# A change to a kernel

A Trainium2 kernel in Tile for eight cores. Each change is traced through the code before it is run; then its result is given, and at the end why.

## The inputs

From the reference program:

~~~python
D_MODEL = 1024
BATCH = 1
SEQ = 1024
DEPTH = 2
CHUNK = 64
Q_BLOCK = 128
N_A_LAYERS = DEPTH // 2
N_B_LAYERS = DEPTH - N_A_LAYERS
HEAD_DIM = 64
FOX_HEADS = D_MODEL // HEAD_DIM
DIFF_HEADS = D_MODEL // (2 * HEAD_DIM)
DIFF_V_DIM = 2 * HEAD_DIM
D_FF = 2816
CONV_WIDTH = 3
ROPE_THETA = 10000.0
LN_EPS = 1e-5
RMS_EPS = 1e-5
DN_ALPHA = (2 * DEPTH) ** 0.25
DN_BETA = (8 * DEPTH) ** -0.25
kernel_name = 'yoco_fox_diffattn_convffn_deepnorm'
_drawn_inputs = setup_float32
def setup_float32(seed: int = 0) -> dict:
    key = jax.random.key(0)
    ks = jax.random.split(key, 20)
    d = D_MODEL
    f32 = jnp.float32
    nrm = lambda k, shape, sc: jax.random.normal(k, shape, f32) * sc
    return {
        'x': jax.random.normal(ks[0], (BATCH, SEQ, d), f32),
        'a_w_in': nrm(ks[1], (N_A_LAYERS, d, 3 * d + FOX_HEADS), d ** -0.5),
        'a_b_f': jax.random.uniform(ks[2], (N_A_LAYERS, FOX_HEADS), f32, 1.0, 6.0),
        'a_w_out': nrm(ks[3], (N_A_LAYERS, d, d), DN_BETA * d ** -0.5),
        'kv_w': nrm(ks[4], (d, 2 * DIFF_HEADS * HEAD_DIM + DIFF_HEADS * DIFF_V_DIM), d ** -0.5),
        'b_w_q': nrm(ks[5], (N_B_LAYERS, d, 2 * DIFF_HEADS * HEAD_DIM), d ** -0.5),
        'b_lambda': nrm(ks[6], (N_B_LAYERS, 4, HEAD_DIM), 0.1),
        'b_subln_g': 1.0 + nrm(ks[7], (N_B_LAYERS, DIFF_V_DIM), 0.02),
        'b_w_out': nrm(ks[8], (N_B_LAYERS, DIFF_HEADS * DIFF_V_DIM, d), DN_BETA * d ** -0.5),
        'ffn_w_in': nrm(ks[9], (DEPTH, d, 2 * D_FF), d ** -0.5),
        'ffn_conv_w': nrm(ks[10], (DEPTH, CONV_WIDTH, 2 * D_FF), CONV_WIDTH ** -0.5),
        'ffn_conv_b': nrm(ks[11], (DEPTH, 2 * D_FF), 0.02),
        'ffn_w_out': nrm(ks[12], (DEPTH, D_FF, d), DN_BETA * D_FF ** -0.5),
        'ln_attn_g': 1.0 + nrm(ks[13], (DEPTH, d), 0.02),
        'ln_attn_b': nrm(ks[14], (DEPTH, d), 0.02),
        'ln_ffn_g': 1.0 + nrm(ks[15], (DEPTH, d), 0.02),
        'ln_ffn_b': nrm(ks[16], (DEPTH, d), 0.02),
    }
def setup_float32(seed=0):
    import zlib
    import numpy as np
    out = dict(_drawn_inputs(seed))
    spreads = {}
    factors = {'b_subln_g': 8.0, 'ffn_conv_b': 5.87}
    for name, (base, spread) in spreads.items():
        noise = np.random.default_rng([zlib.crc32(name.encode()), seed]).standard_normal(out[name].shape)
        drawn = base * np.exp(spread * noise) if base else spread * noise
        out[name] = __import__('jax').numpy.asarray(drawn.astype(out[name].dtype))
    for name, factor in factors.items():
        out[name] = (out[name] * factor).astype(out[name].dtype)
    return out
def setup_inputs():
    return {k: jnp.asarray(v).astype(jnp.bfloat16) for k, v in setup_float32(0).items()}
~~~

## The kernel

This version passes the check below.

~~~python
import math
import numpy as np
import ml_dtypes
import concourse.tile as tile
import concourse.bass as bass
from concourse import mybir
BF = mybir.dt.bfloat16
F32 = mybir.dt.float32
A = mybir.AluOpType
AF = mybir.ActivationFunctionType
AX = mybir.AxisListType
G = [list(range(8))]
ALPHA = 4.0 ** 0.25
LINIT = 0.8 - 0.6 * math.exp(-0.3)
NEG = -1e30
bf = ml_dtypes.bfloat16
def input_shard_spec():
    return {}
def _consts():
    I = np.eye(128, dtype=np.float32)
    q = np.arange(128)
    mA = np.where(q[None, :] > q[:, None], NEG, 0.0)
    mD = np.where((q[:, None] < 64) & (q[None, :] >= 64), NEG, 0.0)
    rot = np.zeros((128, 128), np.float32)
    for b in (0, 64):
        for d in range(32):
            rot[b + d + 32, b + d] = -1.0
            rot[b + d, b + d + 32] = 1.0
    selA = np.zeros((128, 64), np.float32)
    selB = np.zeros((128, 64), np.float32)
    for t in range(64):
        selA[t, t] = ALPHA
        selB[64 + t, t] = ALPHA
    inv = 1.0 / (10000.0 ** (np.arange(0, 64, 2, dtype=np.float32) / 64))
    ang = np.arange(1024, dtype=np.float32)[None, :] * inv[q % 32][:, None]
    cb = np.concatenate([I, ALPHA * I, mA, mA.T, mD, mD.T, rot, selA, selB, np.cos(ang), np.sin(ang)], axis=1).astype(bf)
    tri = (q[:, None] <= q[None, :]).astype(np.float32)
    ones = np.ones((128, 128), np.float32)
    pm = np.where((q[:, None] % 64) == (q[None, :] % 64), 0.5, 0.0).astype(np.float32)
    cf = np.concatenate([tri, ones, pm], axis=1).astype(np.float32)
    return cb, cf
def kernel(tc, ins, outs):
    nc = tc.nc
    PS = bass.MemoryType.PSUM
    cb_np, cf_np = _consts()
    cb_d = nc.inline_tensor(cb_np, name="cbf")
    cf_d = nc.inline_tensor(cf_np, name="cf32")
    pid = nc.sync.partition_id()
    class Ordered:
        def __init__(self, e):
            self.e = e
        def __getattr__(self, n):
            f = getattr(self.e, n)
            def w(*a, **k):
                return tc.keep_in_program_order(f(*a, **k))
            return w
    V, S = nc.vector, nc.scalar
    T, P, SP = Ordered(nc.tensor), Ordered(nc.gpsimd), Ordered(nc.sync)
    mm = T.matmul
    import contextlib
    st = contextlib.ExitStack()
    with st:
        cp = st.enter_context(tc.tile_pool(name="const", bufs=1))
        wp = st.enter_context(tc.tile_pool(name="wts", bufs=1))
        ap_ = st.enter_context(tc.tile_pool(name="act", bufs=1))
        tp = st.enter_context(tc.tile_pool(name="tmp", bufs=2))
        ps_a = st.enter_context(tc.tile_pool(name="ps_a", bufs=4, space=PS))
        ps_t = st.enter_context(tc.tile_pool(name="ps_t", bufs=2, space=PS))
        ps_y = st.enter_context(tc.tile_pool(name="ps_y", bufs=1, space=PS))
        DI = mybir.DependencyInfo
        SYNC, NOSYNC = mybir.DependencyClass.Sync, mybir.DependencyClass.NoSync
        def dep(frm, to, cls):
            tc.add_manual_dep(frm.ins, to.ins.name, DI(cls, mybir.DependencyReason.DATA), reason="order")
        bulk = []
        def bload(out, in_):
            i = SP.dma_start(out, in_)
            d = 3 if len(bulk) < 42 else 2
            if len(bulk) >= d:
                dep(i, bulk[-d], SYNC)
            bulk.append(i)
        def acc():
            return ps_a.tile([128, 512], F32, name="acc")
        def ytile(h):
            return ps_y.tile([128, 512], F32, name=f"y{h}")
        def misc(shape, dt):
            return ps_t.tile(shape, dt, name="misc")
        cb = cp.tile([128, 1024 + 2048], BF, name="cb")
        SP.dma_start(cb[:, 0:128], cb_d[:, 0:128])
        ident = cb[:, 0:128]
        identa = cb[:, 128:256]
        mA, mAT, mD, mDT, rot = (cb[:, 256 + 128 * i:384 + 128 * i] for i in range(5))
        sel = (cb[:, 896:960], cb[:, 960:1024])
        cosT = cb[:, 1024:2048]
        sinT = cb[:, 2048:3072]
        cf = cp.tile([128, 384], F32, name="cf")
        tri, ones, pm = cf[:, 0:128], cf[:, 128:256], cf[:, 256:384]
        xs, xb = [], []
        def load_x(j):
            if j % 3 == 0:
                xb.append(wp.tile([128, 3, 1024], BF, name=f"wfo{j // 3}"))
            t = xb[j // 3][:, j % 3, :]
            SP.dma_start(t, ins["x"][0, 128 * j:128 * j + 128, :])
            xs.append(t)
        for j in range(4):
            load_x(j)
        w_in = wp.tile([128, 8, 386], BF, name="w_in")
        wv = ins["a_w_in"][0].rearrange("(k p) n -> p k n", p=128)
        wf0 = cp.tile([128, 8, 2], BF, name="wf0")
        SP.dma_start(wf0[:], wv[:, :, bass.ds(pid * 2 + 3072, 2)])
        bf0 = cp.tile([128, 2], BF, name="bf0")
        SP.dma_start(bf0[:], ins["a_b_f"][0:1, bass.ds(pid * 2, 2)].to_broadcast([128, 2]))
        for i in (2, 1, 0):
            SP.dma_start(w_in[:, :, 128 * i:128 * i + 128], wv[:, :, bass.ds(pid * 128 + 1024 * i, 128)])
            if i == 2:
                SP.dma_start(cf[:], cf_d[:, :])
            if i == 0:
                SP.dma_start(cb[:, 128:1024], cb_d[:, 128:1024])
            if i == 0:
                for j in range(4, 8):
                    load_x(j)
        lnr = cp.tile([48, 128], BF, name="lnr")
        cvr = cp.tile([4, 2, 2, 352], BF, name="cvr")
        lamb = cp.tile([128, 4, 64], BF, name="lamb")
        subg = cp.tile([128, 1], BF, name="subg")
        xown = cp.tile([128, 1024], BF, name="xown")
        w_o = {}
        def load_wo(l):
            w_o[l] = wp.tile([128, 8, 1024], BF, name="w_o")
            nm = ("a_w_out", "b_w_out")[l]
            for kk in range(8):
                bload(w_o[l][:, kk, :], ins[nm][0, 128 * kk:128 * kk + 128, :])
        for h in range(2):
            bload(xown[64 * h:64 * h + 64, :], ins["x"][0, bass.ds(pid * 64 + 512 * h, 64), :])
        for i, (nm, l) in enumerate((("ln_attn_g", 0), ("ln_attn_b", 0), ("ln_ffn_g", 0), ("ln_ffn_b", 0), ("ln_attn_g", 1), ("ln_attn_b", 1))):
            SP.dma_start(lnr[8 * i:8 * i + 8, :], ins[nm][l].rearrange("(b p) -> b p", p=128))
        load_wo(0)
        for l in range(2):
            for gv in range(2):
                SP.dma_start(cvr[0:3, l, gv, :], ins["ffn_conv_w"][l, :, bass.ds(pid * 352 + 2816 * gv, 352)])
                SP.dma_start(cvr[3:4, l, gv, :], ins["ffn_conv_b"][l:l + 1, bass.ds(pid * 352 + 2816 * gv, 352)])
        SP.dma_start(lamb[:], ins["b_lambda"][0:1].to_broadcast([128, 4, 64]))
        SP.dma_start(subg[:], ins["b_subln_g"][0].rearrange("(p o) -> p o", o=1))
        wfi = {}
        def load_wfi(l):
            t = wp.tile([128, 8, 2, 352], BF, name="wfi")
            v = ins["ffn_w_in"][l].rearrange("(k p) n -> p k n", p=128)
            for gv in range(2):
                for kk in range(0, 8, 2):
                    bload(t[:, kk:kk + 2, gv, :], v[:, kk:kk + 2, bass.ds(pid * 352 + 2816 * gv, 352)])
            wfi[l] = t
        wfo = {}
        def load_wfo(l):
            r = []
            for c in range(8):
                t = wp.tile([128, 3, 1024], BF, name=f"wfo{c}")
                base = ins["ffn_w_out"][l, 352 * c:352 * c + 352, :]
                bload(t[:, 0, :], base[0:128, :])
                bload(t[:, 1, :], base[128:256, :])
                bload(t[0:96, 2, :], base[256:352, :])
                r.append(t)
            wfo[l] = r
        load_wfi(0)
        w_kq_ = []
        def load_kq():
            w_kq = wp.tile([128, 8, 386], BF, name="w_in")
            w_kq_.append(w_kq)
            qv = ins["b_w_q"][0].rearrange("(k p) n -> p k n", p=128)
            kv = ins["kv_w"].rearrange("(k p) n -> p k n", p=128)
            for c in range(2):
                bload(w_kq[:, :, 64 * c:64 * c + 64], qv[:, :, bass.ds(pid * 64 + 512 * c, 64)])
                bload(w_kq[:, :, 128 + 64 * c:192 + 64 * c], kv[:, :, bass.ds(pid * 64 + 512 * c, 64)])
            for k in range(0, 8, 4):
                bload(w_kq[:, k:k + 4, 256:384], kv[:, k:k + 4, bass.ds(pid * 128 + 1024, 128)])
            bload(cb[:, 1024:2048], cb_d[:, 1024:2048])
            bload(cb[:, 2048:3072], cb_d[:, 2048:3072])
        mhalf = cp.tile([128, 4], F32, name="mhalf")
        V.memset(mhalf[:], -0.5)
        epsv = cp.tile([128, 2], F32, name="epsv")
        V.memset(epsv[:, 0:1], 0.0)
        V.memset(epsv[:, 1:2], 1e-5)
        lnT = cp.tile([128, 48], F32, name="lnT")
        lnTb = cp.tile([128, 48], BF, name="lnTb")
        cvT = cp.tile([128, 2, 2, 3, 4], F32, name="cvT")
        lam = cp.tile([128, 1], F32, name="lam")
        subs = cp.tile([128, 1], F32, name="subs")
        def setup_late():
            t = misc([128, 48], BF)
            T.transpose(t[:], lnr[:], ident[0:48, 0:48])
            V.tensor_copy(lnT[:], t[:])
            V.tensor_copy(lnTb[:], t[:])
            t = misc([128, 2, 2, 3, 4], BF)
            for l in range(2):
                for gv in range(2):
                    for c in range(3):
                        n = 96 if c == 2 else 128
                        T.transpose(t[0:n, l, gv, c, :], cvr[:, l, gv, 128 * c:128 * c + n], ident[0:4, 0:4])
            for gv in range(2):
                f = 0.5 if gv else 1.0
                V.tensor_scalar(cvT[:, :, gv, 0:2, :], t[:, :, gv, 0:2, :], f, None, op0=A.mult)
                V.tensor_scalar(cvT[0:96, :, gv, 2, :], t[0:96, :, gv, 2, :], f, None, op0=A.mult)
            pr = tp.tile([128, 2, 64], F32, name="lpr", bufs=1)
            V.tensor_tensor(pr[:], lamb[:, 0:4:2, :], lamb[:, 1:4:2, :], op=A.mult)
            sm = tp.tile([128, 2], F32, name="lsm", bufs=1)
            V.tensor_reduce(sm[:], pr[:], axis=AX.X, op=A.add)
            ex = tp.tile([128, 2], F32, name="lex", bufs=1)
            S.activation(ex[:], sm[:], AF.Exp)
            V.tensor_scalar(lam[:], ex[:, 1:2], ex[:, 0:1], -LINIT, op0=A.subtract, op1=A.add)
            V.tensor_scalar(subs[:], subg[:], 1.0 - LINIT, None, op0=A.mult)
        XT = [ap_.tile([128, 8, 8, 64], BF, name=f"XT{h}") for h in range(2)]
        IX = [2 * (kk // 4) + kk % 2 + 4 * (kk % 4 // 2) for kk in range(8)]
        KO = [0, 1, 4, 5, 2, 3, 6, 7]
        Qa = [[ap_.tile([128, 512], BF, name=f"Qa{c}{h}") for h in range(2)] for c in range(2)]
        Ka = [[ap_.tile([128, 512], BF, name=f"Ka{c}{h}") for h in range(2)] for c in range(2)]
        Va = [ap_.tile([128, 2, 65], BF, name=f"Va{j}") for j in range(8)]
        Qd = [[ap_.tile([128, 512], BF, name=f"Qd{c}{h}") for h in range(2)] for c in range(2)]
        Kd = [[ap_.tile([128, 512], BF, name=f"Kd{c}{h}") for h in range(2)] for c in range(2)]
        Vd = [ap_.tile([128, 129], BF, name=f"Vd{j}") for j in range(8)]
        U32 = mybir.dt.float32
        one2 = float(np.array([0x3f803f80], np.uint32).view(np.float32)[0])
        def setone(t_ap):
            P.memset(t_ap.bitcast(U32), one2)
        bfb = cp.tile([128, 2], BF, name="bfb")
        for i in range(2):
            P.tensor_copy(w_in[:, :, 256 + 128 + i], wf0[:, :, 1 - i])
            P.tensor_copy(bfb[:, i:i + 1], bf0[:, 1 - i:2 - i])
        cpad = [ap_.tile([128, 4, 2, 64], BF, name=f"cpad{h}") for h in range(2)]
        mpad = [ap_.tile([128, 4, 2, 64], BF, name=f"mpad{h}") for h in range(2)]
        dpad = [ap_.tile([128, 4, 2, 64], BF, name=f"dpad{h}") for h in range(2)]
        for h in range(2):
            V.memset(cpad[h][:].bitcast(U32), 0.0)
            V.memset(mpad[h][:].bitcast(U32), 0.0)
        for h in range(2):
            setone(Qa[0][h][64:96, :])
            setone(Ka[0][h][96:128, :])
            setone(Qa[1][h][0:32, :])
            setone(Ka[1][h][32:64, :])
            P.memset(Qa[1][h][32:64, :].bitcast(U32), 0.0)
        for j in range(8):
            P.memset(Va[j][:, :, 64:65], 1.0)
        for h in range(2):
            P.memset(dpad[h][:].bitcast(U32), 0.0)
        for h in range(2):
            setone(Kd[0][h][64:96, :])
            setone(Kd[1][h][0:64, :])
        for j in range(8):
            P.memset(Vd[j][:, 128:129], 1.0)
        hs = [ap_.tile([128, 3, 512], BF, name=f"hs{h}") for h in range(2)]
        for h in range(2):
            P.memset(hs[h][96:128, 2, :], 0.0)
        cp_flip = [0]
        def evac(out, in_):
            cp_flip[0] ^= 1
            if cp_flip[0]:
                S.copy(out, in_)
            else:
                V.tensor_copy(out, in_)
        class Sched:
            def __init__(self):
                self.clk, self.ev = [12.0, 0.0, 0.0, 0.0], {}
            def set(self, name, lat, dma=0.0):
                t = max(self.clk[0:3])
                if dma:
                    t = max(t + 0.9, self.clk[3]) + dma
                    self.clk[3] = t
                self.ev[name] = t + lat
            def run(self, streams):
                alive = [[g, 0.0, None, (0, 0.0)] for g in streams]
                while alive:
                    best = None
                    for s_ in alive:
                        t = s_[1]
                        if s_[2] is not None:
                            if s_[2] not in self.ev:
                                continue
                            t = max(t, self.ev[s_[2]])
                        t = max(t, self.clk[0])
                        key = (t, s_[3])
                        if best is None or key < best[2]:
                            best = (t, s_, key)
                    assert best is not None, "no stage can run"
                    t, s_, _ = best
                    self.clk[0] = t
                    s_[2] = None
                    try:
                        r = next(s_[0])
                    except StopIteration:
                        alive.remove(s_)
                        continue
                    if isinstance(r, str):
                        s_[2] = r
                        continue
                    if isinstance(r, int):
                        s_[3] = (r, self.clk[0])
                        continue
                    pe, dve, act, lat = r
                    self.clk[0] += pe
                    end = self.clk[0]
                    for i, c in ((1, dve), (2, act)):
                        if c:
                            self.clk[i] = max(self.clk[i], self.clk[0]) + c
                            end = max(end, self.clk[i] if lat is not None else self.clk[i] - 2.0)
                    s_[1] = end + (lat or 0.0)
        sch = Sched()
        zt = cp.tile([128, 64], BF, name="zt")
        V.memset(zt[:].bitcast(U32), 0.0)
        def warm(n):
            if n > 0:
                b = acc()
                for i in range(n):
                    mm(b[0:64, :].rearrange("p (a b) -> p a b", a=8), lhsT=zt[:], rhs=zt[:].unsqueeze(1).to_broadcast([128, 8, 64]), start=True, stop=True)
        warm(9)
        done = {}
        def finished(what, fn):
            done[what] = done.get(what, 0) + 1
            if done[what] == 2:
                fn()
        def x_stage(h):
            for jj in range(4):
                j = 4 * h + jj
                t = misc([128, 8, 128], BF)
                for kk in range(8):
                    T.transpose(t[:, IX[kk], :], xs[j][:, 128 * kk:128 * kk + 128], ident)
                o = XT[h][:, :, 2 * jj:2 * jj + 2, :].rearrange("p k r t -> p k (r t)")
                if jj % 2 or h:
                    S.copy(o, t[:])
                    yield 0.6, 0, 0.9, None
                else:
                    V.tensor_copy(o, t[:])
                    yield 0.6, 0.6, 0, None
        def rhs(h, kk):
            return XT[h][:, IX[kk]].rearrange("p r t -> p (r t)")
        def lhs(h, jj, kk):
            return XT[h][:, IX[kk], 2 * jj:2 * jj + 2, :].rearrange("p r t -> p (r t)")
        lsum = ap_.tile([128, 8, 2], F32, name="lsum")
        pre = ap_.tile([128, 8, 2], F32, name="pre")
        V.memset(pre[:, 0, :], 0.0)
        def flat(t):
            return t.rearrange("p a b -> p (a b)")
        def qkv_stage(h):
            z = tp.tile([128, 4, 2], F32, name=f"fz{h}", bufs=1)
            for jj in range(4):
                a = acc()
                j = 4 * h + jj
                for kk in range(8):
                    mm(a[:, 0:130], lhsT=lhs(h, jj, kk), rhs=w_in[:, kk, 256:386], start=(kk == 0), stop=(kk == 7))
                V.tensor_tensor(z[:, jj, :], a[:, 128:130], bfb[:], op=A.add)
                S.copy(Va[j][:, :, 0:64], a[:, 0:128].rearrange("p (c d) -> p c d", c=2))
                yield 0.55, 0.1, 0.2, None
            ls = lsum[:, 4 * h:4 * h + 4, :]
            S.activation(ls, z[:], AF.Softplus, scale=-1.0)
            yield 0, 0, 1.5 - 1.2 * h, None
            sch.set(f"sp{h}", 0)
            bk = acc()
            def proj(b, m):
                for kk in range(8):
                    mm(b[:], lhsT=w_in[:, kk, 128 * m:128 * m + 128], rhs=rhs(h, kk), start=(kk == 0), stop=(kk == 7))
                    if kk == 3:
                        yield 1.05, 0, 0, None
            yield from proj(bk, 1)
            for i in range(4 - h):
                V.tensor_tensor(pre[:, 4 * h + i + 1, :], pre[:, 4 * h + i, :], ls[:, i, :], op=A.add)
            for c in range(2):
                sl = slice(64 * c, 64 * c + 64)
                S.copy(Ka[c][h][sl, :], bk[sl, :])
            yield 1.05, 0.4, 1.0, None
            bq = acc()
            for kk in range(8):
                mm(bq[:], lhsT=w_in[:, kk, 0:128], rhs=rhs(h, kk), start=(kk == 0), stop=(kk == 7))
                if kk == 4:
                    c_ps = misc([128, 4, 2], F32)
                    mm(c_ps[:], lhsT=tri, rhs=ls, start=True, stop=False)
                    mm(c_ps[:], lhsT=ones, rhs=pre[:, 4 * h:4 * h + 4, :], start=False, stop=True)
                    r1 = tp.tile([128, 4, 2], F32, name=f"cr1{h}", bufs=1)
                    V.tensor_copy(cpad[h][:, :, :, 0], c_ps[:])
                    V.tensor_tensor(r1[:], c_ps[:], cpad[h][:, :, :, 0], op=A.subtract)
                    V.tensor_copy(cpad[h][:, :, :, 1], r1[:])
                    V.tensor_tensor(cpad[h][:, :, :, 2], r1[:], cpad[h][:, :, :, 1], op=A.subtract)
            for c in range(2):
                sl = slice(64 * c, 64 * c + 64)
                S.mul(Qa[c][h][sl, :], bq[sl, :], 0.125)
            yield 2.1, 0.3, 1.0, None
            if h == 0:
                sch.set("xb", 0.0)
            t = misc([128, 4, 128], BF)
            for j in range(4):
                T.transpose(t[:, j, :], flat(cpad[h][:, j]), ident)
            V.tensor_copy(Ka[0][h][64:96, :], flat(t[64:96]))
            V.tensor_copy(Ka[1][h][0:32, :], flat(t[0:32]))
            yield 0.25, 0.7, 0, None
        def send(name, out_ap, in_ap, stream, **kw):
            with tc.collective(replica_groups=G, shared_outs=[out_ap], sems=1, stream=stream) as cc:
                (r,) = cc.sems
                inc = cc.remote_dma_broadcast_einops(out_ap, in_ap, remote_sem=r, **kw)
                cc.wait_inc(r, inc, acquire=[out_ap])
        def pass1(h, Q, K, rows, msk, negm):
            np_ = negm if h == 0 else tp.tile([128, 4, 2, 2], F32, name="negp", bufs=1)
            for jj in range(4):
                for kh in range(h + 1):
                    for c in range(2):
                        rs = slice(*rows[c])
                        b = acc()
                        n = 128 * (jj + 1) if kh == h else 512
                        mm(b[:, 0:n], lhsT=Q[c][h][rs, 128 * jj:128 * jj + 128], rhs=K[c][kh][rs, 0:n], start=True, stop=(kh != h))
                        if kh == h:
                            mm(b[:, n - 128:n], lhsT=ident, rhs=msk, start=False, stop=True)
                        o = np_[:, jj, 1 - c:2 - c] if h == 0 else np_[:, jj, 1 - c, kh:kh + 1]
                        V.tensor_reduce(o, b[:, 0:n], axis=AX.X, op=A.max, negate=True)
                        yield n / 2000 + 0.05, n / 960 + 0.08, 0, None
            if h:
                V.tensor_reduce(negm[:], np_[:], axis=AX.X, op=A.min)
        def pass2(h, Q, K, rows, mskT, pts):
            for i in range(4 * h + 4):
                q0 = max(0, i - 4 * h) * 128
                n = 512 - q0
                ih, ii = i // 4, i % 4
                diag = i >= 4 * h
                p = tp.tile([128, 2 * n], BF, name=f"{'pt' if h else 'pa'}{i}", bufs=1)[:].rearrange("p (c q) -> p c q", c=2)
                for c in range(2):
                    rs = slice(*rows[c])
                    b = acc()
                    mm(b[:, 0:n], lhsT=K[c][ih][rs, 128 * ii:128 * ii + 128], rhs=Q[c][h][rs, q0:512], start=True, stop=not diag)
                    if diag:
                        mm(b[:, 0:128], lhsT=ident, rhs=mskT, start=False, stop=True)
                    S.activation(p[:, c, 0:n], b[:, 0:n], AF.Exp)
                    yield n / 2000 + 0.05, 0, n / 1200 + 0.05, None
                pts.append((p, q0))
        def av(h, pts, Vt, w, fin):
            def mms(jj):
                o = acc()
                ov = o[:, 0:2 * w].rearrange("p (c d) -> p c d", c=2)
                nk = 4 * h + jj + 1
                for c in range(2):
                    for i in range(nk):
                        p, q0 = pts[i]
                        mm(ov[:, c, :], lhsT=p[:, c, 128 * jj - q0:128 * jj - q0 + 128], rhs=Vt(i, c), start=(i == 0), stop=(i == nk - 1))
                return fin(ov)
            ot = tp.tile([128, 8, 64], BF, name=f"ot{h}", bufs=1)
            def tail(jj, on):
                t = misc([128, 128], BF)
                T.transpose(t[:], on, ident)
                return ot[:, 2 * jj:2 * jj + 2, :].rearrange("p a b -> p (a b)"), t[:]
            prev = None
            for jj in range(4):
                on = mms(jj)
                yield 2 * (4 * h + jj + 1) * w * 0.0006, 0.4, 0, (0.4 if jj == 3 else None)
                if prev is not None:
                    ev_ot(*tail(jj - 1, prev))
                    yield 0.05, 0.15, 0, None
                prev = on
            yield 0, 0, 0, 0.5
            ev_ot(*tail(3, prev))
            oo[h] = ot
        oo = {}
        def fox(h):
            negm = tp.tile([128, 4, 2], F32, name=f"negm{h}", bufs=1)
            if h:
                yield "p00"
            yield from pass1(h, Qa, Ka, ((0, 96), (0, 128)), mA, negm)
            sch.set(f"p0{h}", -0.5)
            V.tensor_copy(mpad[h][:, :, :, 32], negm[:])
            V.tensor_tensor(mpad[h][:, :, :, 33], negm[:], mpad[h][:, :, :, 32], op=A.subtract)
            yield 0, 0.6, 0, 0.2
            t = misc([128, 4, 128], BF)
            for jj in range(4):
                T.transpose(t[:, jj, :], flat(mpad[h][:, jj]), ident)
            V.tensor_copy(Qa[0][h][96:128, :], flat(t[96:128]))
            V.tensor_copy(Qa[1][h][32:64, :], flat(t[32:64]))
            yield 0.25, 0.7, 0, 0.1
            pts = []
            if h == 0:
                yield "sp1"
            yield from pass2(h, Qa, Ka, ((0, 128), (0, 128)), mAT, pts)
            def fin(ov):
                rl = tp.tile([128, 2], F32, name=f"rl{h}")
                V.reciprocal(rl[:], ov[:, :, 64])
                on = tp.tile([128, 2, 64], BF, name=f"on{h}")
                V.tensor_tensor(on[:], ov[:, :, 0:64], rl[:].unsqueeze(2).to_broadcast([128, 2, 64]), op=A.mult)
                return on[:].rearrange("p c d -> p (c d)")
            yield from av(h, pts, lambda i, c: Va[i][:, c, :], 65, fin)
            a2a_o(h, f"o0{h}")
        def ev_ot(o, t):
            S.copy(o, t)
        def a2a_o(h, nm):
            r = tp.tile([128, 8, 64], BF, name=f"or{h}", bufs=1)
            send(nm, r[:], oo[h][:], f"s{h}", rearrange="R p S c -> S p R c")
            oo[h] = r
            sch.set(nm, 2.0, 0.4)
        xsend = {}
        def residual(y, h, first, own):
            if first:
                for dh in range(2):
                    mm(y[64 * dh:64 * dh + 64, :], lhsT=sel[h], rhs=xown[:, 512 * dh:512 * dh + 512], start=True, stop=False, skip_group_check=True)
            else:
                for b in range(4):
                    for dh in range(2):
                        mm(y[64 * dh:64 * dh + 64, 128 * b:128 * b + 128], lhsT=own[:, IX[4 * dh + b], :], rhs=identa, start=(b == 0), stop=False, skip_group_check=True)
        def ln_stats(y, out):
            st6 = tp.tile([128, 6], F32, name="st6")
            V.bn_stats(st6[:], y[:])
            mv = tp.tile([128, 2], F32, name="mv")
            V.bn_aggr(mv[:], st6[:])
            V.scalar_tensor_tensor(mv[:, 1:2], mv[:, 0:1], mv[:, 0:1], mv[:, 1:2], op0=A.mult, op1=A.add)
            yield 0, 1.1, 0, 0.2
            cps = misc([128, 2], F32)
            mm(cps[:], lhsT=pm, rhs=epsv[:], start=True, stop=False)
            mm(cps[:], lhsT=pm, rhs=mv[:], start=False, stop=True)
            me = tp.tile([128, 2], F32, name="me")
            V.tensor_scalar(me[:, 0:1], cps[:, 0:1], -1.0, None, op0=A.mult)
            V.scalar_tensor_tensor(me[:, 1:2], me[:, 0:1], cps[:, 0:1], cps[:, 1:2], op0=A.mult, op1=A.add)
            rs = tp.tile([128, 1], F32, name="rs")
            P.tensor_tensor(rs[:], me[:, 1:2], mhalf[:, 0:1], op=A.pow)
            yield 0.1, 0.4, 0, 1.1
            out.extend((me, rs))
        def ln_send(y, h, gi, nm):
            o = []
            yield from ln_stats(y, o)
            me, rs = o
            xn = tp.tile([128, 512], BF, name="xn")
            V.tensor_scalar(xn[:], y[:], me[:, 0:1], rs[:, 0:1], op0=A.add, op1=A.mult)
            yield 0, 0.75, 0, 0.15
            own = tp.tile([128, 8, 64], BF, name=f"own{h}", bufs=1)
            gv_, bv_ = (lnTb[:, 8 * gi + 8 * i:8 * gi + 8 * i + 8].rearrange("p (d b) -> p b d", d=2) for i in range(2))
            for p in range(2):
                ov = own[:, 4 * p:4 * p + 4, :].rearrange("p (d b) t -> p b d t", d=2)
                t = misc([128, 2, 2, 64], BF)
                for b in range(2):
                    T.transpose(t[:, b].rearrange("p a b -> p (a b)"), xn[:, 128 * (2 * p + b):128 * (2 * p + b) + 128], ident)
                nb = 2 - p
                gx = tp.tile([128, 2, 2, 64], BF, name="gx", bufs=1)
                V.tensor_tensor(gx[:, 0:nb], t[:, 0:nb], gv_[:, 2 * p:2 * p + nb, :].unsqueeze(3).to_broadcast([128, nb, 2, 64]), op=A.mult)
                V.tensor_tensor(ov[:, 0:nb], gx[:, 0:nb], bv_[:, 2 * p:2 * p + nb, :].unsqueeze(3).to_broadcast([128, nb, 2, 64]), op=A.add)
                if p:
                    for dh in range(2):
                        k = 4 * dh + 3
                        S.activation(own[:, IX[k], :], t[:, 1, dh, :], AF.Identity, bias=lnT[:, 8 * gi + 8 + k:8 * gi + 9 + k], scale=lnT[:, 8 * gi + k:8 * gi + k + 1])
                yield 0.12, 0.7 - 0.3 * p, 0.6 * p, None
                sch.set(nm + "ab"[p], 2.0, 1.5)
            with tc.collective(replica_groups=G, shared_outs=[XT[h][:]], sems=2, stream=f"s{h}") as cc:
                for p in range(2):
                    out = XT[h][:, 4 * p:4 * p + 4]
                    inc = cc.remote_dma_broadcast_einops(out, own[:, 4 * p:4 * p + 4, :], remote_sem=cc.sems[p], repeat="R p k c -> S p k R c")
                for p in range(2):
                    cc.wait_inc(cc.sems[p], inc, acquire=[XT[h][:, 4 * p:4 * p + 4]])
            xsend[h] = own
        def outproj(l, h, gi, nm):
            y = ytile(h)
            orv = oo[h]
            residual(y, h, l == 0, xsend.get(h))
            for kk in range(8):
                for dh in range(2):
                    mm(y[64 * dh:64 * dh + 64, :], lhsT=orv[:, kk, :], rhs=w_o[l][:, kk, 512 * dh:512 * dh + 512], start=False, stop=(kk == 7), skip_group_check=True)
            if l == 0:
                finished("o", lambda: (load_kq(), load_wo(1)))
            yield 2.6, 0, 0, 0.1
            yield from ln_send(y, h, gi, nm)
        hist = {}
        hrec = {}
        def ffn1(l, h):
            pend = []
            def tail(c, n, g, v):
                th = tp.tile([128, 512], BF, name="th", bufs=1)
                S.activation(th[0:n, :], g[0:n, :], AF.Tanh, scale=0.5)
                V.scalar_tensor_tensor(th[0:n, :], th[0:n, :], 1.0, g[0:n, :], op0=A.add, op1=A.mult)
                V.tensor_tensor(hs[h][0:n, c, :], th[0:n, :], v[0:n, :], op=A.mult)
                r = tp.tile([128, 8, 64], BF, name=f"hr{h}{c}", bufs=1)
                send(f"h{l}{h}{c}", r[:], hs[h][:, c, :], f"s{h}", rearrange="R p (S c) -> S p R c")
                hrec[h, c] = r
            for c in range(3):
                n = 96 if c == 2 else 128
                res = []
                for gv in range(2):
                    b = acc()
                    for ki, kk in enumerate(KO):
                        if ki == 4 and c == 0 and gv == 0:
                            yield f"x{2 * l + 1}{h}b"
                        mm(b[0:n, :], lhsT=wfi[l][:, kk, gv, 128 * c:128 * c + n], rhs=rhs(h, kk), start=(ki == 0), stop=(ki == 7))
                        if ki in (2, 5):
                            yield 0.78, 0, 0, None
                    if c == 2 and gv == 1 and l == 0:
                        finished("f1", lambda: load_wfi(1))
                    u = tp.tile([128, 514], BF, name=f"u{gv}{h}", bufs=1)
                    if h == 0:
                        V.memset(u[0:n, 0:2], 0.0)
                    else:
                        V.tensor_copy(u[0:n, 0:2], hist[(c, gv)][0:n, :])
                    S.copy(u[0:n, 2:514], b[0:n, :])
                    if h == 0:
                        hist[(c, gv)] = tp.tile([128, 2], BF, name=f"hist{c}{gv}")
                        V.tensor_copy(hist[(c, gv)][0:n, :], u[0:n, 512:514])
                    w = [cvT[0:n, l, gv, c, i:i + 1] for i in range(4)]
                    a = tp.tile([128, 512], BF, name=f"cv{gv}{h}")
                    S.activation(a[0:n, :], b[0:n, :], AF.Identity, bias=w[3], scale=w[2])
                    V.scalar_tensor_tensor(a[0:n, :], u[0:n, 1:513], w[1], a[0:n, :], op0=A.mult, op1=A.add)
                    V.scalar_tensor_tensor(a[0:n, :], u[0:n, 0:512], w[0], a[0:n, :], op0=A.mult, op1=A.add)
                    res.append(a)
                    yield 0.54, 1.3, 1.0, None
                    if gv == 0 and pend:
                        cc = pend.pop()
                        tail(*cc)
                        yield 0, 1.0, 0.5, None
                        sch.set(f"h{l}{h}{cc[0]}", 2.0, 0.4)
                pend.append((c, n, *res))
            yield 0, 0, 0, 0.8
            tail(*pend[0])
            yield 0, 1.0, 0.5, 0
            sch.set(f"h{l}{h}2", 2.0, 0.4)
        def ffn2(l, h, y):
            residual(y, h, False, xsend[h])
            for c in range(3):
                yield f"h{l}{h}{c}"
                for rr in range(8):
                    n = 96 if c == 2 else 128
                    for dh in range(2):
                        mm(y[64 * dh:64 * dh + 64, :], lhsT=hrec[h, c][0:n, rr, :], rhs=wfo[l][rr][0:n, c, 512 * dh:512 * dh + 512], start=False, stop=(rr == 7 and c == 2), skip_group_check=True)
                    if rr in (2, 5):
                        yield 0.78, 0, 0, None
                yield 0.54, 0, 0, None
            if l == 0:
                finished("f2", lambda: (load_wfo(1), load_gbf()))
            yield 0, 0, 0, 0.1
        gbf_ = []
        def load_gbf():
            gbf = cp.tile([128, 1024], BF, name="xown")[:].rearrange("p (i c) -> p i c", i=2)
            gbf_.append(gbf)
            for i, nm in enumerate(("ln_ffn_g", "ln_ffn_b")):
                for dh in range(2):
                    SP.dma_start(gbf[64 * dh:64 * dh + 64, i, :], ins[nm][1:2, 512 * dh:512 * dh + 512].to_broadcast([64, 512]))
        def final(y, h):
            o = []
            yield from ln_stats(y, o)
            me, rs = o
            xn = tp.tile([128, 512], BF, name="xn")
            V.tensor_scalar(xn[:], y[:], me[:, 0:1], rs[:, 0:1], op0=A.add, op1=A.mult)
            V.tensor_tensor(xn[:], xn[:], gbf_[0][:, 0, :], op=A.mult)
            fo = tp.tile([128, 512], BF, name=f"fo{h}", bufs=1)
            V.tensor_tensor(fo[:], xn[:], gbf_[0][:, 1, :], op=A.add)
            r = XT[h][:].rearrange("p k r t -> p k (r t)")
            send(f"f{h}", r, fo[:], f"s{h}", repeat="R p c -> S p R c")
            for dh in range(2):
                dst = outs[0][0, 512 * h:512 * h + 512, 512 * dh:512 * dh + 512].rearrange("(r t) c -> t r c", t=64)
                (nc.sync if dh else nc.scalar).dma_start(dst, r[64 * dh:64 * dh + 64])
            yield 0, 1.5, 0, None
        def kq_stage(h):
            raws, t1s = [], []
            w_kq = w_kq_[0]
            for m in range(2):
                b = acc()
                for ki, kk in enumerate(KO):
                    if ki == 4 and m == 0:
                        yield f"x2{h}b"
                    mm(b[:], lhsT=w_kq[:, kk, 128 * m:128 * m + 128], rhs=rhs(h, kk), start=(ki == 0), stop=(ki == 7))
                    if ki in (2, 5):
                        yield 0.78, 0, 0, None
                raw = tp.tile([128, 512], BF, name=f"raw{h}")
                if m == 0:
                    S.mul(raw[:], b[:], 0.125)
                else:
                    S.copy(raw[:], b[:])
                raws.append(raw)
                t1 = tp.tile([128, 512], BF, name=f"rt1{h}")
                V.tensor_tensor(t1[:], raw[:], cosT[:, 512 * h:512 * h + 512], op=A.mult)
                t1s.append(t1)
                yield 0.54, 0.3, 0.5, None
            def vproj(jj):
                a = acc()
                for kk in range(8):
                    mm(a[:, 0:128], lhsT=lhs(h, jj, kk), rhs=w_kq[:, kk, 256:384], start=(kk == 0), stop=(kk == 7))
                S.copy(Vd[4 * h + jj][:, 0:128], a[:, 0:128])
                return 0.45, 0, 0.2, None
            yield vproj(0)
            for m in range(2):
                b = acc()
                mm(b[:], lhsT=rot, rhs=raws[m][:], start=True, stop=True)
                t2 = tp.tile([128, 512], BF, name="rt2")
                V.tensor_tensor(t2[:], b[:], sinT[:, 512 * h:512 * h + 512], op=A.mult)
                Td = (Qd, Kd)[m]
                for c in range(2):
                    sl = slice(64 * c, 64 * c + 64)
                    V.tensor_tensor(Td[c][h][sl, :], t1s[m][sl, :], t2[sl, :], op=A.add)
                yield 0.3, 1.2, 0, None
                if m == 0:
                    yield vproj(1)
            for jj in range(2, 4):
                yield vproj(jj)
        def diff(h):
            negm = tp.tile([128, 4, 2], F32, name=f"negm{h}", bufs=1)
            if h:
                yield "p10"
            yield from pass1(h, Qd, Kd, ((0, 64), (64, 128)), mD, negm)
            sch.set(f"p1{h}", -0.5)
            V.tensor_copy(dpad[h][:, :, :, 0], negm[:])
            yield 0, 0.3, 0, 0.2
            t = misc([128, 4, 128], BF)
            for jj in range(4):
                T.transpose(t[:, jj, :], flat(dpad[h][:, jj]), ident)
            V.tensor_copy(Qd[0][h][64:96, :], flat(t[64:96]))
            V.tensor_copy(Qd[1][h][0:64, :], flat(t[0:64]))
            yield 0.25, 0.7, 0, 0.1
            pts = []
            yield from pass2(h, Qd, Kd, ((0, 96), (0, 128)), mDT, pts)
            def fin(ov):
                rl = tp.tile([128, 2], F32, name=f"rl{h}")
                V.reciprocal(rl[:], ov[:, :, 128])
                r2 = tp.tile([128, 1], F32, name="r2")
                V.tensor_tensor(r2[:], rl[:, 1:2], lam[:], op=A.mult)
                o2 = tp.tile([128, 128], F32, name="o2")
                V.tensor_scalar(o2[:], ov[:, 1, 0:128], r2[:, 0:1], None, op0=A.mult)
                od = tp.tile([128, 128], F32, name="od")
                V.scalar_tensor_tensor(od[:], ov[:, 0, 0:128], rl[:, 0:1], o2[:], op0=A.mult, op1=A.add)
                ss = tp.tile([128, 1], F32, name="ss")
                S.activation(o2[:], od[:], AF.Square, accum_out=ss[:])
                V.tensor_scalar(ss[:], ss[:], 1.0 / 128, 1e-5, op0=A.mult, op1=A.add)
                rr = tp.tile([128, 1], F32, name="rr")
                P.tensor_tensor(rr[:], ss[:], mhalf[:, 0:1], op=A.pow)
                on = tp.tile([128, 128], BF, name=f"ond{h}")
                S.activation(on[:], od[:], AF.Copy, scale=rr[:, 0:1])
                return on[:]
            yield from av(h, pts, lambda i, c: Vd[i][:], 129, fin)
            V.tensor_scalar(oo[h][:], oo[h][:], subs[:, 0:1], None, op0=A.mult)
            a2a_o(h, f"o1{h}")
        def half(h):
            if h:
                yield "xb"
                yield 1
            yield from x_stage(h)
            finished("x", lambda: load_wfo(0))
            yield from qkv_stage(h)
            sch.set(f"k0{h}", 0.0)
            yield f"k0{h}"
            if h:
                yield "k00"
                setup_late()
            yield 0
            yield from fox(h)
            yield f"o0{h}"
            yield 0
            yield from outproj(0, h, 0, f"x1{h}")
            yield f"x1{h}a"
            yield 2
            yield from ffn1(0, h)
            yield 1
            y = ytile(h)
            yield from ffn2(0, h, y)
            yield 0
            yield from ln_send(y, h, 2, f"x2{h}")
            yield f"x2{h}a"
            yield 1
            yield from kq_stage(h)
            sch.set(f"k1{h}", 1.5)
            yield f"k1{h}"
            if h:
                yield "k10"
            yield 0
            yield from diff(h)
            yield f"o1{h}"
            yield 0
            yield from outproj(1, h, 4, f"x3{h}")
            yield f"x3{h}a"
            yield 2
            yield from ffn1(1, h)
            yield 1
            y = ytile(h)
            yield from ffn2(1, h, y)
            yield 0
            yield from final(y, h)
        sch.run([half(0), half(1)])
~~~

## The check

Each version is built for the chip and then run in the instruction-level simulator with its race detector on. The run must end, and the outputs must be finite and agree with the reference within bounds. A version can fail by a data race, a semaphore race, a deadlock, NaN or inf, wrong values, a read of memory that it has not written, or a refusal by the build. The simulator fills memory that was never written with NaN and refuses most reads of bytes that still belong to an earlier tile. Tile gives a tile its slot at its first write; tiles of one tag take their slots in the order in which the code first writes them, while other ready work may be reordered; a deadlock over slots is found when the kernel is built.

## Change 1, to the kernel above

~~~diff
--- before.py
+++ after.py
@@ -698,25 +698,40 @@
             yield 0.25, 0.7, 0, 0.1
             pts = []
             yield from pass2(h, Qd, Kd, ((0, 96), (0, 128)), mDT, pts)
-            def fin(ov):
+            od = tp.tile([128, 4, 128], F32, name="od4", bufs=1)
+            ss = tp.tile([128, 4], F32, name="ss4", bufs=1)
+            sq = tp.tile([128, 128], BF, name="sq", bufs=1)
+            for jj in range(4):
+                o = acc()
+                ov = o[:, 0:258].rearrange("p (c d) -> p c d", c=2)
+                nk = 4 * h + jj + 1
+                for c in range(2):
+                    for i in range(nk):
+                        p, q0 = pts[i]
+                        mm(ov[:, c, :], lhsT=p[:, c, 128 * jj - q0:128 * jj - q0 + 128], rhs=Vd[i][:], start=(i == 0), stop=(i == nk - 1))
                 rl = tp.tile([128, 2], F32, name=f"rl{h}")
                 V.reciprocal(rl[:], ov[:, :, 128])
-                r2 = tp.tile([128, 1], F32, name="r2")
-                V.tensor_tensor(r2[:], rl[:, 1:2], lam[:], op=A.mult)
-                o2 = tp.tile([128, 128], F32, name="o2")
-                V.tensor_scalar(o2[:], ov[:, 1, 0:128], r2[:, 0:1], None, op0=A.mult)
-                od = tp.tile([128, 128], F32, name="od")
-                V.scalar_tensor_tensor(od[:], ov[:, 0, 0:128], rl[:, 0:1], o2[:], op0=A.mult, op1=A.add)
-                ss = tp.tile([128, 1], F32, name="ss")
-                S.activation(o2[:], od[:], AF.Square, accum_out=ss[:])
-                V.tensor_scalar(ss[:], ss[:], 1.0 / 128, 1e-5, op0=A.mult, op1=A.add)
-                rr = tp.tile([128, 1], F32, name="rr")
-                P.tensor_tensor(rr[:], ss[:], mhalf[:, 0:1], op=A.pow)
-                on = tp.tile([128, 128], BF, name=f"ond{h}")
-                S.activation(on[:], od[:], AF.Copy, scale=rr[:, 0:1])
-                return on[:]
-            yield from av(h, pts, lambda i, c: Vd[i][:], 129, fin)
-            V.tensor_scalar(oo[h][:], oo[h][:], subs[:, 0:1], None, op0=A.mult)
+                V.tensor_tensor(rl[:, 1:2], rl[:, 1:2], lam[:], op=A.mult)
+                V.tensor_scalar(od[:, jj, :], ov[:, 1, 0:128], rl[:, 1:2], None, op0=A.mult)
+                V.scalar_tensor_tensor(od[:, jj, :], ov[:, 0, 0:128], rl[:, 0:1], od[:, jj, :], op0=A.mult, op1=A.add)
+                S.activation(sq[:], od[:, jj, :], AF.Square, scale=128.0 ** -0.5, accum_out=ss[:, jj:jj + 1])
+                yield 2 * nk * 0.07, 0.9, 0.3, None
+            rr = tp.tile([128, 4], F32, name="rr4", bufs=1)
+            P.tensor_scalar(rr[:], ss[:], 1e-5, -0.5, op0=A.add, op1=A.pow)
+            on = tp.tile([128, 4, 128], BF, name="ond4", bufs=1)
+            for jj in range(4):
+                if jj % 2:
+                    V.tensor_scalar(on[:, jj, :], od[:, jj, :], rr[:, jj:jj + 1], None, op0=A.mult)
+                else:
+                    S.activation(on[:, jj, :], od[:, jj, :], AF.Copy, scale=rr[:, jj:jj + 1])
+            yield 0, 0.4, 0.6, 1.2
+            t = misc([128, 4, 128], BF)
+            for jj in range(4):
+                T.transpose(t[:, jj, :], on[:, jj, :], ident)
+            ot = tp.tile([128, 8, 64], BF, name=f"ot{h}", bufs=1)
+            S.mul(flat(ot[:]), flat(t[:]), subs[:, 0:1])
+            oo[h] = ot
+            yield 0.25, 0, 0.5, None
             a2a_o(h, f"o1{h}")
         def half(h):
             if h:
~~~

### Trace

1. Hunk list; there is only one hunk, inside `diff(h)`.
 - The nested `fin` and the call to `av` go, and with them tags `r2`, `o2`, `od`, `ss`, `rr`, `ond{h}`, the in-place `V.tensor_scalar(oo[h]...)` by `subs`, and four `misc` tiles of [128,128].
 - New `tmp` tiles with `bufs=1`: `od4` [128,4,128] F32, `ss4` [128,4] F32, `sq` [128,128] BF, `rr4` [128,4] F32, `ond4` [128,4,128] BF. None carries `h` in its tag, so both halves share one slot each.
 - The score-value loop is inlined over `acc()` and `Vd`; `rl{h}` is updated in place.
 - The RMS factor becomes one `P.tensor_scalar`, the transposes share one `misc` tile, and `S.mul` evacuates into `ot{h}` with `subs`.

2. Matmul loop, h=0. For jj=0, nk=1: `ov` is `o[:, 0:258]`, 1032 bytes of a 2 KiB bank, viewed as [128,2,129]. `Vd[0][:]` is [128,129], so the widths agree. p index 0 has q0=0, columns 0:128. For jj=3, i=3: q0=384, columns 0:128 of n=128. For h=1, jj=2, nk=7: i=6 has q0=256, columns 256-256=0:128; i=0 has q0=0, columns 256:384. For jj=3, i=7, q0=384 and the slice is again 0:128. All lie inside p.

3. Do the two groups in one bank disturb each other? The c=0 chain ends with `stop` before the c=1 chain starts. The start of c=1 clears the written-bits of the bank, but per the Trainium skill's PSUM page only bits are cleared, not data, and c=0 receives no more matmuls. The sums at columns 0 to 128 survive. The readers are V instructions on the same tile, ordered by Tile.

4. Arithmetic per jj. `V.reciprocal(rl[:], ov[:, :, 128])` takes both denominators; column 128 of `Vd` is the memset 1.0. `rl[:, 1:2]` becomes lam/l2. `od[:, jj, :]` becomes ov1·lam/l2, then ov0/l1 plus that value. The removed code had the same sign and the same operands through `r2` and `o2`. Each V instruction has at most a single PSUM tensor input; in the `V.scalar_tensor_tensor` the other tensor input, `od`, is in SBUF. The in-place operands match element for element, and they start in quadrant 0 like everything else here.

5. Is the in-place read-after-write on V ordered? The vector page warns that the drain does not protect a per-partition scalar read by the next op. Here `rl[:, 1:2]` is written and then read as a pointer scalar. The kernel holds no tile_critical block, and Tile tracks such dependencies and emits the semaphores, so the wait is present.

6. RMS. `S.activation(sq[:], od[:, jj, :], AF.Square, scale=128.0 ** -0.5, accum_out=ss[:, jj:jj + 1])` squares od/√128, so the sum is the mean of squares. The activation tables page states that the accumulator adds the fp32 results, so the BF output `sq`, which nothing reads, costs no precision. The accumulator column is F32. Columns 0 to 3 are each written before `rr` reads [128,4]. The old code also pointed `accum_out` at a fresh, unwritten tile, and each column is treated likewise.

7. `P.tensor_scalar(rr[:], ss[:], 1e-5, -0.5, op0=A.add, op1=A.pow)` gives (mean+1e-5)^-0.5, the old value of `rr`. Operands are in SBUF, so GpSimd may read them. The kernel uses pow on this engine only through `tensor_tensor` with `mhalf`. Whether the two-op tensor_scalar form with pow is accepted there is a separate question; the Trainium skill does not say, and no printed line refuses it. This remains a residual doubt. The base is positive, so no NaN arises.

8. Normalising. jj=0 and 2 go to S with a pointer scale, jj=1 and 3 to V with a pointer scalar. Each writes its own 128 columns of `ond4`, so all four are written before the transposes read them. The output is BF and the input F32, both in SBUF.

9. Transposes and evacuation. `t` is [128,4,128] BF, 1024 bytes, one bank, and each transpose output starts at a multiple of 256 bytes with unit step. `flat(t[:])` is [128,512] and `flat(ot[:])` is [128,512]; the old `ot[:, 2*jj:2*jj+2, :]` covers columns 128jj to 128jj+127, which is the same place. Partitions are the value dimension after the transpose, so `subs[:, 0:1]` applies per partition as the removed line did. `S.mul` with an AP maps onto the engine's scale, which may be a [128,1] pointer. The earlier use passes 0.125, so acceptance of an AP by the builder method is not shown. `subs` is written in `setup_late` by h=1 before `fox(1)`. h=0 meets diff only after `outproj(0)`, `ffn1` and `kq_stage`, the same distance before its old read.

10. Shared single slots: can h=1 first write `od4` while code of h=0 still has accesses to emit, with PE held in program order? h=0 has four loop trips and two yields between its first `od` write and its last `ond4` read. Before h=1 writes `od4` it must pass `yield "p10"`, which is set at the end of pass1 of h=0, then 16+8 pass1 score pieces: jj=0..3, kh=0..1, c=0..1 is 16 yields in all (the count of 24 is wrong). After that come 16 pass2 pieces, with more exps than the 8 pieces of h=0. Both have priority 0, and h=0 has the earlier times.

11. In numbers, pass1 of h=1 takes at least 8×0.61 µs of V for kh=0 alone, about 4.9, then 16 exps of roughly 0.16 to 0.48. The tail of h=0 after pass1 is 8 exps of about 0.16 to 0.48, four trips near 0.9 on V, and a 1.2 latency. Thus h=0 emits its `ond4` transposes first, and every accessor of its tiles precedes the first write by h=1. The wait for slots points backward, so no cycle forms.

12. `ot{h}` and `rl{h}` are also used by fox of the same half, whose accesses were emitted before the o0 event. `send` then reads `oo[h]`, newly set to `ot`, before `a2a_o` replaces it. The name is assigned before use.

13. Space, in bytes per partition with 32-byte padding. Const 14176, weights 82976, act 49792. Tmp without the tags concerned is 61632. Removed: o2 1024, od 1024, ond0 and ond1 1024, r2, ss, rr 192, in all 3264. Added: 2048+256+1024+32+32=3392. The new total is 211968 against about 212,800, leaving about 800. Growth is only 128 and it fits. PSUM keeps 4+2+2 banks.

14. Scheduling. The yields are four-tuples that `Sched.run` unpacks, and `sch.set` for `o1{h}` still runs in `a2a_o`, so `yield f"o1{h}"` can be met. No semaphore is touched by hand.

15. Weighing: arithmetic, coverage and order agree with the removed code. The riskiest new access is the single-slot `od4` shared by both halves, closed by `yield "p10"` and the longer passes of h=1. What remains is builder acceptance of `P.tensor_scalar` with pow and of `S.mul` with an AP, plus a thin space margin. The forecast is a pass, with a refusal by the build as the likeliest alternative.

Verdict before the run: it passes the check (chance of passing: 80 in 100).

### Result

The version was refused by the build.

~~~text
AssertionError: tensor_scalar on nc.gpsimd: op0=add and op1=pow must each be one of bypass, add, subtract, mult, max, min, is_equal, is_gt, is_ge, is_le, is_lt, the Pool engine's TENSOR_SCALAR op set (neuron-cc: NCC_IXCG966 "Instruction engine check failed (Pool)"; a bit-vector op pair is a Vector-engine-only form there, NCC_IBIR766). not_equal and the bit-vector ops run on nc.vector.tensor_scalar; divide, pow, mod and abs_max on neither engine's tensor_scalar
~~~

## Trying a fix

The message refuses `P.tensor_scalar(rr[:], ss[:], 1e-5, -0.5, op0=A.add, op1=A.pow)`, the line that the change set in: add is in the Pool engine's TENSOR_SCALAR op set, pow is not, and pow runs on neither engine's tensor_scalar. Moving the line to V would therefore not cure it. Step 7 of the trace left this form as a doubt. A repair must keep (mean + 1e-5)^-0.5 for all four columns. The kernel's accepted form of pow is `P.tensor_tensor` with `mhalf`, which is [128, 4] F32 and filled with -0.5, so it matches `ss` and `rr` as it stands. The add goes to V, as in the removed code. The other printed uses of pow, in `ln_stats`, already have the accepted form.

~~~diff
--- before.py
+++ after.py
@@ -718,5 +718,6 @@
                 yield 2 * nk * 0.07, 0.9, 0.3, None
             rr = tp.tile([128, 4], F32, name="rr4", bufs=1)
-            P.tensor_scalar(rr[:], ss[:], 1e-5, -0.5, op0=A.add, op1=A.pow)
+            V.tensor_scalar(ss[:], ss[:], 1e-5, None, op0=A.add)
+            P.tensor_tensor(rr[:], ss[:], mhalf[:], op=A.pow)
             on = tp.tile([128, 4, 128], BF, name="ond4", bufs=1)
             for jj in range(4):
~~~

Pow now runs only in the tensor_tensor form that the kernel already uses, over [128, 4] operands in SBUF, so this refusal should go. Tile orders the four accumulator writes, the add in place and the Pool read. No tile is added, so the trace's total of 211968 bytes stands. What remains is a fault behind the first: `S.mul` with `subs[:, 0:1]` may be refused, or the shared single slots may fail; both look unlikely. Chance of passing: 86 in 100.

The patched version passed the check.

The run confirms that the build accepts the split form and that the rest of the change passes with it, `S.mul` with `subs[:, 0:1]` and the shared single slots included. The patched version was not run on a chip. The patch cures the fault for the check and gives up the single fused instruction. "The other printed uses of pow, in `ln_stats`" is one use. No other place needs mending.

## Why change 1 failed

The deciding rule rests on the build's message: an op is judged together with its instruction form and engine, and each op of a Pool tensor_scalar must be in that form's own set. The operands, the schedule and the slots play no part. Before the change, the power in `diff` was a tensor_tensor op, which this check does not cover, and its tensor_scalar held only mult and add.

On a chip. The build refuses this version, so no program exists and nothing reaches a chip.

The trace in hindsight. Step 7 is where the trace missed the fault. It quoted the exact line, noted that the kernel uses pow on this engine "only through `tensor_tensor` with `mhalf`", and went on because "no printed line refuses it". That leaves the op pair undecided on the absence of a rule. Step 15 kept the doubt, yet the verdict still put a pass at 80.

The printed code held a clue: `ln_stats` and `diff` of the passing kernel both spend a constant tile and a separate instruction on the power. In `diff` a V tensor_scalar with two ops stands before it, and the power is still kept out of it. That is a clue, not the rule.

Step 10 also miscounts, without effect on the result. Besides the four yields of the loop, one yield, not two, stands between the first `od` write and the last `ond4` read, because the second comes after the transposes.

The other doubt, in step 9, about `S.mul` with an AP, does not hold: the patched version carries that line unchanged and passed. The thin space margin of step 13 does not bite either, since the patched version has the same tiles. Its growth of 128 bytes, 3264 out and 3392 in, is right.

To carry over. When a change fuses two instructions into one `tensor_scalar`, check each of its two ops against the set allowed for that engine and that instruction form. `pow` in a GpSimd `tensor_tensor` is no evidence for `pow` in a `tensor_scalar`.
